# A change to a kernel

A Trainium2 kernel in Tile for eight cores. Each change is traced through the code before it is run; then its result is given, and at the end why.

## The inputs

From the reference program:

~~~python
D_MODEL = 2048
BATCH = 1
SEQ = 256
DEPTH = 1
PLE_DIM = 256
D_FF = ((8 * D_MODEL // 3 + 255) // 256) * 256
MIX_WIDTH = D_MODEL
GDN_HEAD_DIM = 128
GDN_WIDTH = MIX_WIDTH // 2
GDN_HEADS = GDN_WIDTH // GDN_HEAD_DIM
SSM_HEAD_DIM = 64
SSM_WIDTH = MIX_WIDTH - GDN_WIDTH
SSM_HEADS = SSM_WIDTH // SSM_HEAD_DIM
SSM_GROUPS = 2
SSM_STATE = 128
CONV_K = 4
CHUNK = 64
EPS = 1e-6
GDN_QKV_DIM = 3 * GDN_WIDTH
SSM_XBC_DIM = SSM_WIDTH + 2 * SSM_GROUPS * SSM_STATE
IN_SIZES = (GDN_QKV_DIM, GDN_WIDTH, GDN_HEADS, GDN_HEADS, SSM_WIDTH, SSM_XBC_DIM, SSM_HEADS)
IN_DIM = sum(IN_SIZES)
IN_SPLITS = tuple(int(s) for s in np.cumsum(IN_SIZES)[:-1])
kernel_name = 'hybrid_gdn_ssd_macaron_block'
~~~

The reference program's inputs, by name, type and shape, before any split over the cores:

~~~text
x: bfloat16 [1, 256, 2048]
p: bfloat16 [1, 1, 256, 256]
ffn1_norm: bfloat16 [1, 2048]
ffn1_w_gate: bfloat16 [1, 2048, 5632]
ffn1_w_up: bfloat16 [1, 2048, 5632]
ffn1_w_down: bfloat16 [1, 5632, 2048]
mix_norm: bfloat16 [1, 2048]
w_in: bfloat16 [1, 2048, 6688]
gdn_conv_w: bfloat16 [1, 4, 3072]
gdn_a_log: bfloat16 [1, 8]
gdn_dt_bias: bfloat16 [1, 8]
gdn_out_norm: bfloat16 [1, 128]
ssm_conv_w: bfloat16 [1, 4, 1536]
ssm_conv_b: bfloat16 [1, 1536]
ssm_a_log: bfloat16 [1, 16]
ssm_dt_bias: bfloat16 [1, 16]
ssm_d: bfloat16 [1, 16]
ssm_out_norm: bfloat16 [1, 1024]
w_out: bfloat16 [1, 2048, 2048]
ffn2_norm: bfloat16 [1, 2048]
ffn2_w_gate: bfloat16 [1, 2048, 5632]
ffn2_w_up: bfloat16 [1, 2048, 5632]
ffn2_w_down: bfloat16 [1, 5632, 2048]
ple_norm: bfloat16 [1, 2048]
ple_w_gate: bfloat16 [1, 2048, 2048]
ple_w_proj: bfloat16 [1, 256, 2048]
ple_post_norm: bfloat16 [1, 2048]
final_norm: bfloat16 [2048]
~~~

## The kernel

This version passes the check below.

~~~python
import concourse.bass as bass
from concourse import mybir
C = ("core_a", "core_b", "hbm")
BF = mybir.dt.bfloat16
F32 = mybir.dt.float32
I32 = mybir.dt.int32
ALU = mybir.AluOpType
ACT = mybir.ActivationFunctionType
G = [list(range(8))]
EPS = 1e-6
def input_shard_spec():
    return {
        "ffn1_w_gate": (None, None, C),
        "ffn1_w_up": (None, None, C),
        "ffn1_w_down": (None, C, None),
        "ffn2_w_gate": (None, None, C),
        "ffn2_w_up": (None, None, C),
        "ffn2_w_down": (None, C, None),
        "ple_w_gate": (None, None, C),
        "ple_w_proj": (None, None, C),
        "gdn_a_log": (None, C),
        "gdn_dt_bias": (None, C),
        "ssm_a_log": (None, C),
        "ssm_dt_bias": (None, C),
        "ssm_d": (None, C),
        "ssm_out_norm": (None, C),
    }
def kernel(tc, ins, outs):
    nc = tc.nc
    pools = []
    def pool(name, bufs=1, psum=False):
        p = (tc.psum_pool if psum else tc.sbuf_pool)(name=name, bufs=bufs)
        pools.append(p)
        return p.__enter__()
    cst = pool("cst")
    wp = pool("wp")
    act = pool("act")
    wk = pool("wk", bufs=2)
    w1 = pool("w1", bufs=1)
    acc = pool("acc", bufs=3, psum=True)
    sma = pool("sma", bufs=3, psum=True)
    smb = pool("smb", bufs=2, psum=True)
    half = [0]
    tf = pool("tf", bufs=3)
    bg = pool("bg", bufs=4)
    def accp(shape=(128, 512), dt=F32):
        return acc.tile(list(shape), dt, name="accp")
    def smp(shape=(128, 512), dt=F32):
        return (sma, smb)[half[0]].tile(list(shape), dt, name=f"smp{half[0]}")
    mm = nc.tensor.matmul
    nc.scalar.preload_act_table_set("natural_log_exp_and_others")
    V = nc.vector
    S = nc.scalar
    P = nc.gpsimd
    bias = cst.tile([128, 4], F32, name="bias")
    for i, v in enumerate((1.0, EPS, 128.0 * EPS * EPS)):
        V.memset(bias[:, i:i + 1], v)
    one, eps, eps2 = (bias[:, i:i + 1] for i in range(3))
    def rsq(out, in_, alpha, beta=eps):
        S.activation(out, in_, ACT.Ln, scale=alpha, bias=beta)
        S.activation(out, out, ACT.Exp, scale=-0.5)
    def sigmoid(out, in_):
        n = out.shape[0]
        V.tensor_scalar(out=out, in0=in_, scalar1=-43.0, scalar2=None, op0=ALU.max)
        S.activation(out, out, ACT.Exp, scale=-1.0)
        S.activation(out, out, ACT.Ln, bias=one[0:n])
        S.activation(out, out, ACT.Exp, scale=-1.0)
    wca = cst.tile([128, 6, 256], BF, name="wca")
    def load_wca(i, n):
        src = ins[n][:] if n == "final_norm" else ins[n][0]
        nc.sync.dma_start(out=wca[:, i, :], in_=src.rearrange("(c f) -> c f", f=256).unsqueeze(1).to_broadcast([8, 16, 256]))
    load_wca(0, "ffn1_norm")
    wq, wdmas, consts = [], [], []
    def wload(out, in_):
        wq.append((out, in_))
    def issue(n, after=None):
        for _ in range(min(n, len(wq))):
            out, in_ = wq.pop(0)
            d = nc.sync.dma_start(out=out, in_=in_)
            for dep in [after] if after else [w.ins.name for w in wdmas[-3:-2]]:
                tc.add_manual_dep(d.ins, dep, mybir.DependencyInfo(mybir.DependencyClass.Sync, mybir.DependencyReason.DATA), reason="pace")
            after = None
            wdmas.append(d)
            if len(wdmas) > 3:
                for _ in range(2):
                    if consts:
                        consts.pop(0)()
    def load_gu(l):
        tiles = []
        g, u = ins[f"ffn{l}_w_gate"][0], ins[f"ffn{l}_w_up"][0]
        for j, o, n, kk in ((0, 0, 256, 8), (1, 256, 448, 4)):
            t = wp.tile([128, 16, 2 * n], BF, name=f"gu{j}")
            for s, src in ((0, g), (1, u)):
                for k in range(0, 16, kk):
                    wload(t[:, k:k + kk, s * n:(s + 1) * n],
                          src[k * 128:(k + kk) * 128, o:o + n].rearrange("(k p) f -> p k f", p=128))
            tiles.append(t)
        return tiles
    def load_down(l):
        t = wp.tile([128, 6, 2048], BF, name="wd")
        d = ins[f"ffn{l}_w_down"][0]
        for k in range(5):
            wload(t[:, k, :], d[k * 128:(k + 1) * 128, :])
        wload(t[0:64, 5, :], d[640:704, :])
        return t
    gu1 = load_gu(1)
    wd1 = load_down(1)
    issue(1)
    pid_s = nc.sync.partition_id()
    xo = act.tile([128, 2, 256], BF, name="xo")
    for h in range(2):
        nc.sync.dma_start(out=xo[:, h, :],
                          in_=ins["x"][0, bass.ds(pid_s * 16 + h * 128, 16), :].rearrange("a (c f) -> c a f", f=256))
    issue(2)
    rows2 = cst.tile([32, 128], BF, name="rows2")
    cb = cst.tile([1, 3, 128], BF, name="cb")
    sc = cst.tile([128, 8], BF, name="sc")
    p_in = act.tile([128, 2, 256], BF, name="p_in", tag="t_p")
    wpj = wk.tile([128, 2, 256], BF, name="wpj", tag="sg")
    gs = pid_s // 4
    hsl, gsl = bass.ds(pid_s * 128, 128), bass.ds(gs * 128, 128)
    scw = ins["ssm_conv_w"][0]
    D = nc.sync.dma_start
    consts += [
        lambda: D(out=p_in[:], in_=ins["p"][0, 0].rearrange("(h p) f -> p h f", p=128)),
        lambda: D(out=wpj[:], in_=ins["ple_w_proj"][0].rearrange("(k p) f -> p k f", p=128)),
        lambda: load_wca(4, "ple_post_norm"),
        lambda: load_wca(1, "mix_norm"),
        lambda: D(out=rows2[12:16, :], in_=scw[:, hsl]),
        lambda: D(out=rows2[24:25, :], in_=ins["ssm_out_norm"][:, :]),
        lambda: D(out=rows2[25:26, :], in_=ins["gdn_out_norm"][:, :]),
    ]
    for s_ in range(3):
        consts.append(lambda s_=s_: D(out=rows2[s_ * 4:s_ * 4 + 4, :], in_=ins["gdn_conv_w"][0][:, s_ * 1024:(s_ + 1) * 1024][:, hsl]))
    for s_ in range(2):
        consts.append(lambda s_=s_: D(out=rows2[16 + s_ * 4:20 + s_ * 4, :], in_=scw[:, 1024 + s_ * 256:1280 + s_ * 256][:, gsl]))
    for c0, n, w in ((0, "gdn_a_log", 1), (1, "ssm_a_log", 2), (3, "gdn_dt_bias", 1), (4, "ssm_dt_bias", 2), (6, "ssm_d", 2)):
        consts.append(lambda c0=c0, n=n, w=w: D(out=sc[:, c0:c0 + w], in_=ins[n][0:1, :].to_broadcast([128, w])))
    consts += [
        lambda: D(out=cb[0:1, 0, :], in_=ins["ssm_conv_b"][:, hsl]),
        lambda: D(out=cb[0:1, 1, :], in_=ins["ssm_conv_b"][:, 1024:1280][:, gsl]),
        lambda: D(out=cb[0:1, 2, :], in_=ins["ssm_conv_b"][:, 1280:1536][:, gsl]),
        lambda: load_wca(2, "ffn2_norm"),
        lambda: load_wca(3, "ple_norm"),
        lambda: load_wca(5, "final_norm"),
    ]
    win = wp.tile([128, 16, 1056], BF, name="win", tag="win")
    W = ins["w_in"][0]
    wcols = [(0, pid_s * 128), (1, pid_s * 128 + 1024), (2, pid_s * 128 + 2048), (3, pid_s * 128 + 5136),
             (4, gs * 128 + 6160), (5, gs * 128 + 6416), (7, pid_s * 128 + 4112), (6, pid_s * 128 + 3072)]
    wload(win[:, :, 1024:1040], W[:, 4096:4112].rearrange("(k p) f -> p k f", p=128))
    wload(win[:, :, 1040:1056], W[:, 6672:6688].rearrange("(k p) f -> p k f", p=128))
    for i, o in wcols:
        for k in (0, 8):
            wload(win[:, k:k + 8, i * 128:(i + 1) * 128],
                  W[k * 128:(k + 8) * 128, bass.ds(o, 128)].rearrange("(k p) f -> p k f", p=128))
    wo = wp.tile([128, 2, 2048], BF, name="wo")
    for i in range(2):
        wload(wo[:, i, :], ins["w_out"][0][bass.ds(pid_s * 128 + i * 1024, 128), :])
    gu2 = load_gu(2)
    wd2 = load_down(2)
    wpl = wp.tile([128, 16, 256], BF, name="wpl", tag="win")
    for k in (0, 8):
        wload(wpl[:, k:k + 8, :], ins["ple_w_gate"][0][k * 128:(k + 8) * 128, :].rearrange("(k p) f -> p k f", p=128))
    identf = cst.tile([128, 128], F32, name="identf")
    V.memset(identf[:], 1.0)
    P.affine_select(out=identf[:], in_=identf[:], pattern=[[-1, 128]], compare_op=ALU.is_equal, fill=0.0, base=0, channel_multiplier=1)
    e16 = cst.tile([128, 16], F32, name="e16")
    V.tensor_reduce(out=e16[:], in_=identf[:].rearrange("p (r a) -> p a r", a=16), axis=mybir.AxisListType.X, op=ALU.add)
    e16f = cst.tile([128, 8, 16], F32, name="e16f")
    V.tensor_copy(e16f[:], e16[:].unsqueeze(1).to_broadcast([128, 8, 16]))
    ident = cst.tile([128, 128], BF, name="ident")
    V.tensor_copy(ident[:], identf[:])
    sel = cst.tile([128, 8, 8, 16], BF, name="sel")
    def late_constants1():
        V.memset(rows2[:], 0.0)
        V.memset(sel[:], 0.0)
        V.memset(ones[:], 1.0)
        V.memset(onesf[:], 1.0)
        V.memset(msk[:], 1.0)
        V.memset(cin[:, :, 0:3], 0.0)
        V.memset(bia4[:], 0.0)
        for c in range(8):
            V.tensor_copy(sel[:, c, c, :], e16[:])
        V.memset(um[:], 1.0)
        P.affine_select(out=um[:], in_=um[:], pattern=[[1, 128]], compare_op=ALU.is_ge, fill=0.0, base=0, channel_multiplier=-1)
        V.tensor_scalar(out=mneg[:, 0, :], in0=um[:], scalar1=-1.0, scalar2=1e30, op0=ALU.add, op1=ALU.mult)
        V.tensor_scalar(out=mneg[:, 1, :], in0=um[:], scalar1=1e30, scalar2=None, op0=ALU.mult)
        for i, n in ((0, 16), (1, 32), (2, 64)):
            nb = 128 // n
            P.affine_select(out=msk[:, i, :], in_=msk[:, i, :], pattern=[[-n, nb], [0, n]], compare_op=ALU.is_ge, fill=0.0, base=0, channel_multiplier=1)
            P.affine_select(out=msk[:, i, :], in_=msk[:, i, :], pattern=[[n, nb], [0, n]], compare_op=ALU.is_ge, fill=0.0, base=n - 1, channel_multiplier=-1)
        for i in (3, 2, 1):
            V.tensor_sub(msk[:, i, :], msk[:, i, :], msk[:, i - 1, :])
    def late_constants2():
        for j, o in ((0, pid_v), (1, pid_v * 2 + 16), (2, pid_v * 2 + 17)):
            V.tensor_copy(selm[:, j:j + 1], identf[0:32, bass.ds(o, 1)])
        V.tensor_scalar(out=selm[:, 3:4], in0=identf[0:32, bass.ds(pid_v + 8, 1)], scalar1=-1.0, scalar2=None, op0=ALU.mult)
        ps = smp((128, 32), BF)
        nc.tensor.transpose(ps[:], rows2[:], ident[0:32, 0:32])
        V.tensor_copy(pc[:], ps[:])
        for i in range(24):
            V.tensor_scalar(out=dg[:, i, :], in0=ident[:], scalar1=pc[:, i:i + 1], scalar2=None, op0=ALU.mult)
        V.tensor_copy(scf[:], sc[:])
        V.tensor_copy(bia4[:, 0:3], sc[:, 3:6])
        S.activation(nega[:], scf[:, 0:3], ACT.Exp)
        V.tensor_scalar(out=nega[:], in0=nega[:], scalar1=-1.0, scalar2=None, op0=ALU.mult)
        for r in range(2):
            V.tensor_copy(dsk[r * 64:(r + 1) * 64, :], scf[r * 64:(r + 1) * 64, 6 + r:7 + r])
    ones = cst.tile([128, 128], BF, name="ones")
    onesf = cst.tile([1, 128], F32, name="onesf")
    um = cst.tile([128, 128], F32, name="um")
    mneg = cst.tile([128, 2, 128], F32, name="mneg")
    msk = cst.tile([128, 4, 128], BF, name="msk")
    selm = cst.tile([32, 4], F32, name="selm")
    pc = cst.tile([128, 32], F32, name="pc")
    dg = cst.tile([128, 24, 128], BF, name="dg")
    scf = cst.tile([128, 8], F32, name="scf")
    bia4 = cst.tile([128, 4], F32, name="bia4")
    nega = cst.tile([128, 3], F32, name="nega")
    dsk = cst.tile([128, 1], F32, name="dsk")
    cin = cst.tile([128, 6, 259], BF, name="cin")
    def bcast(out, in_, stream, **pat):
        with tc.collective(replica_groups=G, shared_outs=[out], sems=1, stream=stream) as cc:
            cc.remote_dma_broadcast_einops(out, in_, remote_sem=cc.sems[0], **pat)
            cc.wait_inc(cc.sems[0], 16, acquire=[out])
    def val(g):
        while True:
            try:
                next(g)
            except StopIteration as e:
                return e.value
    def sumsq(h_ap, n=1):
        ss = wk.tile([128, n], F32, name=f"ss{n}")
        for i in range(n):
            junk = wk.tile([128, 256], BF, name="junk")
            S.activation(junk[:], h_ap if n == 1 else h_ap[:, i, :], ACT.Square, accum_out=ss[:, i:i + 1])
        yield
        pt = smp((128, n))
        mm(pt[:], e16f[:].rearrange("p r a -> p (r a)"), ss[:], start=True, stop=True)
        rstd = wk.tile([128, n], F32, name=f"rstd{n}")
        rsq(rstd[:], pt[:], 1.0 / 2048)
        return rstd
    def norm_ag(hc, ni, h, dst):
        rstd = val(sumsq(hc))
        y = wk.tile([128, 256], BF, name="y")
        V.scalar_tensor_tensor(out=y[:], in0=hc, scalar=rstd[:], in1=wca[:, ni, :], op0=ALU.mult, op1=ALU.mult)
        yield
        half[0] = h
        pt = smp((128, 2, 128), BF)
        for hh in range(2):
            nc.tensor.transpose(pt[:, hh, :], y[:, hh * 128:(hh + 1) * 128], ident[:])
        own = wk.tile([128, 16, 16], BF, name="own")
        V.tensor_copy(own[:].rearrange("p (c hh) a -> p hh c a", hh=2), pt[:].rearrange("p hh (c a) -> p hh c a", a=16))
        bcast(dst[:, h], own[:], "AB"[h], repeat="R p k a -> S p R k a")
    def norm_ag2(hc, ni, dst):
        rstd = val(sumsq(hc, 2))
        own = wk.tile([128, 2, 16, 16], BF, name="own2", tag="dec")
        for h in range(2):
            y = wk.tile([128, 256], BF, name="y")
            V.scalar_tensor_tensor(out=y[:], in0=hc[:, h, :], scalar=rstd[:, h:h + 1], in1=wca[:, ni, :], op0=ALU.mult, op1=ALU.mult)
            pt = smp((128, 2, 128), BF)
            for hh in range(2):
                nc.tensor.transpose(pt[:, hh, :], y[:, hh * 128:(hh + 1) * 128], ident[:])
            cp = V.tensor_copy(own[:, h].rearrange("p (c hh) a -> p hh c a", hh=2), pt[:].rearrange("p hh (c a) -> p hh c a", a=16))
        bcast(dst[:], own[:], "A", repeat="R p h k a -> S p h R k a")
        return cp
    def ffn(gu, yT, halves, hid, fts):
        h0, n = halves[0], len(halves)
        N = 128 * n
        tsl = slice(h0 * 128, h0 * 128 + N)
        def rhs(kt):
            if n == 2:
                return yT[:, :, :, kt, :].rearrange("p h r a -> p (h r) a")
            return yT[:, h0, :, kt, :]
        for ft in fts:
            t, nn, o = (gu[0], 256, ft * 128) if ft < 2 else (gu[1], 448, (ft - 2) * 128)
            if ft < 5:
                pgu = accp((128, 2, N)) if n == 1 else accp((128, 2, 256))
                for s in range(2):
                    for kt in range(16):
                        mm(pgu[:, s, :], t[:, kt, s * nn + o:s * nn + o + 128], rhs(kt), start=kt == 0, stop=kt == 15)
                    if s == 0:
                        yield
                pg, pu, M = pgu[:, 0, :], pgu[:, 1, :], 128
            else:
                pgu = accp((128, N))
                for kt in range(16):
                    for s in range(2):
                        mm(pgu[s * 64:(s + 1) * 64, :], t[:, kt, s * nn + o:s * nn + o + 64], rhs(kt), start=kt == 0, stop=kt == 15)
                pg, pu, M = pgu[0:64, :], pgu[64:128, :], 64
            th = tf.tile([128, 256], F32, name="th", tag="tf")
            sigmoid(th[0:M, 0:N], pg)
            V.tensor_tensor(out=th[0:M, 0:N], in0=th[0:M, 0:N], in1=pg, op=ALU.mult)
            V.tensor_tensor(out=hid[0:M, ft, tsl], in0=th[0:M, 0:N], in1=pu, op=ALU.mult)
            yield
    def partial(h, n, ops, part):
        po = accp()
        for i, (l, r) in enumerate(ops):
            mm(po[:], l, r, start=i == 0, stop=i == len(ops) - 1)
        if n % 2:
            V.tensor_copy(part[:, n * 512:(n + 1) * 512], po[:])
        else:
            S.copy(part[:, n * 512:(n + 1) * 512], po[:])
    def down(wd, hid, h, part, n):
        ks = [128] * 5 + [64]
        partial(h, n, [(hid[0:K, ft, h * 128:(h + 1) * 128], wd[0:K, ft, n * 512:(n + 1) * 512]) for ft, K in enumerate(ks)], part)
    def send(part, h):
        rc = bg.tile([128, 2048], BF, name="rc", tag="big")
        bcast(rc[:], part[:], "AB"[h], rearrange="R (S a) f -> S (R a) f")
        return rc
    def new_part():
        return bg.tile([128, 2048], BF, name="part", tag="big")
    def reduce_norm(rc, scale, hold, hnew, ni, h, dst):
        half[0] = h
        pr = smp((128, 256))
        for c in range(8):
            mm(pr[:], sel[:, c].rearrange("p c a -> p (c a)"), rc[:, c * 256:(c + 1) * 256], start=c == 0, stop=c == 7)
        V.scalar_tensor_tensor(out=hnew, in0=pr[:], scalar=scale, in1=hold, op0=ALU.mult, op1=ALU.add)
        yield
        half[0] = h
        yield from norm_ag(hnew, ni, h, dst)
    def run(g):
        for _ in g:
            pass
    un = act.tile([128, 2, 256], F32, name="un")
    ur = act.tile([128, 2, 256], BF, name="ur", tag="t_p")
    def ple1():
        pT = wk.tile([128, 2, 2, 128], BF, name="pT", tag="dec")
        pt = smp((128, 2, 2, 128), BF)
        for k in range(2):
            for h in range(2):
                nc.tensor.transpose(pt[:, k, h, :], p_in[:, h, k * 128:(k + 1) * 128], ident[:])
        V.tensor_copy(pT[:], pt[:])
        uo = wk.tile([128, 2, 256], BF, name="uo", tag="dec")
        pu = smp((128, 2, 256))
        for h in range(2):
            for k in range(2):
                mm(pu[:, h, :], pT[:, k, h, :], wpj[:, k, :], start=k == 0, stop=k == 1)
        S.copy(uo[:], pu[:])
        bcast(ur[:], uo[:], "B", rearrange="R (S a) h f -> S (R a) h f")
    def ple2():
        ru = yield from sumsq(ur[:], 2)
        for h in range(2):
            V.scalar_tensor_tensor(out=un[:, h, :], in0=ur[:, h, :], scalar=ru[:, h:h + 1], in1=wca[:, 4, :], op0=ALU.mult, op1=ALU.mult)
    Sg = act.tile([128, 128], BF, name="Sg")
    Ss = act.tile([128, 128], BF, name="Ss")
    h2 = act.tile([128, 2, 256], F32, name="h2")
    st = [{}, {}]
    h1 = act.tile([128, 2, 256], F32, name="h13")
    yT2 = act.tile([128, 2, 8, 16, 16], BF, name="yTb")
    def scalars(h):
        pz = smp((32, 128))
        for kt in range(16):
            mm(pz[:], win[:, kt, 1024:1056], yT2[:, h, :, kt, :], start=kt == 0, stop=kt == 15)
        abT = w1.tile([32, 128], F32, name="abT")
        V.tensor_copy(abT[:], pz[:])
        yield
        pab = smp((128, 4))
        mm(pab[:], abT[:], selm[:], start=True, stop=True)
        yield
        xi = wk.tile([128, 4], F32, name="xi")
        V.tensor_tensor(out=xi[:], in0=pab[:], in1=bia4[:], op=ALU.add)
        sp = wk.tile([128, 4], F32, name="sp")
        V.scalar_tensor_tensor(out=sp[:], in0=xi[:], scalar=-1.0, in1=xi[:], op0=ALU.mult, op1=ALU.min)
        S.activation(sp[:], sp[:], ACT.Exp)
        S.activation(sp[:], sp[:], ACT.Ln, bias=one)
        V.scalar_tensor_tensor(out=sp[:], in0=xi[:], scalar=0.0, in1=sp[:], op0=ALU.max, op1=ALU.add)
        bet = wk.tile([128, 1], F32, name="bet")
        S.activation(bet[:], sp[:, 3:4], ACT.Exp, scale=-1.0)
        g3 = wk.tile([128, 3], F32, name="g3")
        V.tensor_tensor(out=g3[:], in0=sp[:, 0:3], in1=nega[:], op=ALU.mult)
        g3b = tf.tile([128, 3, 128], F32, name="g3b", tag="tf")
        V.tensor_copy(g3b[:], g3[:].unsqueeze(2).to_broadcast([128, 3, 128]))
        pgc = smp((128, 4, 128))
        for r in range(3):
            mm(pgc[:, r, :], g3b[:, r, :], um[:], start=True, stop=True)
        mm(pgc[:, 3, 0:3], um[:], g3[:], start=True, stop=True)
        yield
        gc = wk.tile([128, 3], F32, name="gc")
        V.tensor_copy(gc[:], pgc[:, 3, 0:3])
        aT = tf.tile([128, 4, 128], F32, name="aT", tag="tf")
        for r, q, m in ((3, 0, 1), (0, 0, 0), (1, 1, 0), (2, 2, 0)):
            V.scalar_tensor_tensor(out=aT[:, r, :], in0=pgc[:, q, :], scalar=gc[:, q:q + 1], in1=mneg[:, m, :], op0=ALU.subtract, op1=ALU.add)
        dec = wk.tile([128, 4, 128], BF, name="dec")
        S.activation(dec[:, 3, :], aT[:, 3, :], ACT.Exp, scale=-1.0)
        S.activation(dec[:, 0:3, :], aT[:, 0:3, :], ACT.Exp)
        ex = wk.tile([128, 3], F32, name="ex")
        eR = None
        if h == 0:
            V.tensor_tensor(out=ex[:], in0=pgc[:, 0:3, 127], in1=gc[:], op=ALU.subtract)
            S.activation(ex[:], ex[:], ACT.Exp)
        else:
            S.activation(ex[:], gc[:], ACT.Exp)
            eR = w1.tile([128, 3, 128], BF, name="eR")
            S.activation(eR[:], pgc[:, 0:3, :], ACT.Exp)
        st[h].update(dt=sp, bet=bet, dec=dec, ex=ex, eR=eR)
    def proj(h, b):
        pp = accp((128, 3, 128))
        for i in range(3):
            f = b * 3 + i
            for kt in range(16):
                mm(pp[:, i, :], win[:, kt, f * 128:(f + 1) * 128], yT2[:, h, :, kt, :], start=kt == 0, stop=kt == 15)
            yield
        S.copy(cin[:, b * 3:b * 3 + 3, 3 + h * 128:131 + h * 128], pp[:])
    def conv(h, b):
        pcv = smp((128, 3, 128))
        for i in range(3):
            f = b * 3 + i
            for t in range(4):
                mm(pcv[:, i, :], dg[:, f * 4 + t, :], cin[:, f, h * 128 + t:h * 128 + t + 128], start=t == 0, stop=t == 3 and b == 0)
            if b == 1:
                mm(pcv[:, i, :], cb[0:1, i, :], ones[0:1, :], start=False, stop=True)
        th = tf.tile([128, 3, 128], F32, name="thc", tag="tf")
        sigmoid(th[:], pcv[:])
        o = wk.tile([128, 3, 128], BF, name=f"s2{b}")
        V.tensor_tensor(out=o[:], in0=th[:], in1=pcv[:], op=ALU.mult)
        st[h]["AB"[b]] = o
        yield
    def gates(h):
        pz = accp((128, 2, 128))
        for i in (1, 0):
            for kt in range(16):
                mm(pz[:, i, :], win[:, kt, (6 + i) * 128:(7 + i) * 128], yT2[:, h, :, kt, :], start=kt == 0, stop=kt == 15)
            yield
        sg = wk.tile([128, 2, 128], F32, name="sg", tag="sg")
        sigmoid(sg[:], pz[:])
        V.tensor_tensor(out=sg[:], in0=sg[:], in1=pz[:], op=ALU.mult)
        st[h]["sg"] = sg
    def gdn1(h):
        d = st[h]
        sA, dec, ex, bet = d["A"], d["dec"], d["ex"], d["bet"]
        sq = wk.tile([128, 2, 128], BF, name="sq")
        V.tensor_tensor(out=sq[:, 1, :], in0=sA[:, 1, :], in1=sA[:, 1, :], op=ALU.mult)
        pn = smp((128, 1))
        mm(pn[:], sq[:, 1, :], ones[:, 0:1], start=True, stop=True)
        pk = smp((128, 2, 128))
        mm(pk[:], sA[:, 1, :], sA[:, 0:2, :], start=True, stop=True)
        pT2 = smp((128, 2, 128), BF)
        nc.tensor.transpose(pT2[:, 0, :], sA[:, 1, :], ident[:])
        nc.tensor.transpose(pT2[:, 1, :], sA[:, 2, :], ident[:])
        yield
        rk = wk.tile([128, 1], F32, name="rk")
        rsq(rk[:], pn[:], 1.0)
        beta = wk.tile([128, 2], F32, name="beta")
        V.tensor_scalar(out=beta[:, 0:1], in0=bet[:], scalar1=rk[:], scalar2=rk[:], op0=ALU.mult, op1=ALU.mult)
        L = wk.tile([128, 128], BF, name="L")
        V.scalar_tensor_tensor(out=L[:], in0=pk[:, 1, :], scalar=beta[:, 0:1], in1=dec[:, 3, :], op0=ALU.mult, op1=ALU.mult)
        V.tensor_scalar(out=beta[:, 1:2], in0=bet[:], scalar1=rk[:], scalar2=None, op0=ALU.mult)
        d.update(sq=sq, beta=beta, L=L, pk=pk, pT2=pT2)
    def gdn2(h):
        d = st[h]
        sA, dec, ex, beta, sq, pk = d["A"], d["dec"], d["ex"], d["beta"], d["sq"], d["pk"]
        QT = wk.tile([128, 128], BF, name="QT")
        V.tensor_tensor(out=QT[:], in0=pk[:, 0, :], in1=dec[:, 0, :], op=ALU.mult)
        pT2 = d["pT2"]
        kd = wk.tile([128, 128], BF, name="kd")
        if h == 0:
            V.tensor_scalar(out=kd[:], in0=pT2[:, 0, :], scalar1=ex[:, 0:1], scalar2=None, op0=ALU.mult)
        else:
            V.tensor_scalar(out=kd[:], in0=pT2[:, 0, :], scalar1=ex[:, 0:1], scalar2=beta[:, 0:1], op0=ALU.mult, op1=ALU.mult)
        vb = wk.tile([128, 128], BF, name="vb")
        V.tensor_scalar(out=vb[:], in0=pT2[:, 1, :], scalar1=beta[:, 1:2], scalar2=None, op0=ALU.mult)
        V.scalar_tensor_tensor(out=sq[:, 0, :], in0=sA[:, 0, :], scalar=128.0 * 128.0 * EPS, in1=sA[:, 0, :], op0=ALU.mult, op1=ALU.mult)
        d.update(QT=QT, kd=kd, vb=vb)
        if h == 1:
            qd = w1.tile([128, 128], BF, name="qd")
            V.tensor_tensor(out=qd[:], in0=sA[:, 0, :], in1=d["eR"][:, 0, :], op=ALU.mult)
            d["qd"] = qd
    def ssm1(h):
        d = st[h]
        sB, dec, ex, dt, sg = d["B"], d["dec"], d["ex"], d["dt"], d["sg"]
        pT2 = smp((128, 2, 128), BF)
        nc.tensor.transpose(pT2[:, 0, :], sB[:, 0, :], ident[:])
        if h == 0:
            nc.tensor.transpose(pT2[:, 1, :], sB[:, 1, :], ident[:])
        xt = wk.tile([128, 2, 64], BF, name="xt")
        V.tensor_copy(xt[:].rearrange("p r f -> p (r f)"), pT2[:, 0, :])
        if h == 0:
            Bt = w1.tile([128, 128], BF, name="Bt")
            V.tensor_copy(Bt[:], pT2[:, 1, :])
            xd = w1.tile([128, 2, 64], BF, name="xd")
            for r in range(2):
                V.tensor_scalar(out=xd[:, r, :], in0=pT2[:, 0, r * 64:(r + 1) * 64], scalar1=ex[:, 1 + r:2 + r], scalar2=dt[:, 1 + r:2 + r], op0=ALU.mult, op1=ALU.mult)
        pcb = smp((128, 128))
        mm(pcb[:], sB[:, 1, :], sB[:, 2, :], start=True, stop=True)
        yield
        M = wk.tile([128, 2, 128], BF, name="M")
        for r in range(2):
            V.scalar_tensor_tensor(out=M[:, r, :], in0=dec[:, 1 + r, :], scalar=dt[:, 1 + r:2 + r], in1=pcb[:], op0=ALU.mult, op1=ALU.mult)
        py = smp((128, 128))
        if h == 1:
            Cd = w1.tile([128, 2, 128], BF, name="Cd")
            V.tensor_tensor(out=Cd[:], in0=d["eR"][:, 1:3, :], in1=sB[:, 2, :].unsqueeze(1).to_broadcast([128, 2, 128]), op=ALU.mult)
        for r in range(2):
            rr = slice(r * 64, (r + 1) * 64)
            mm(py[rr, :], xt[:, r, :], M[:, r, :], start=True, stop=h == 0)
            if h == 1:
                mm(py[rr, :], Ss[:, rr], Cd[:, r, :], start=False, stop=True)
        if h == 0:
            pst = smp((128, 128))
            mm(pst[:], Bt[:], xd[:].rearrange("p r f -> p (r f)"), start=True, stop=True)
            S.copy(Ss[:], pst[:])
        yield
        yo = wk.tile([128, 128], F32, name="yo")
        V.scalar_tensor_tensor(out=yo[:], in0=sB[:, 0, :], scalar=dsk[:], in1=py[:], op0=ALU.mult, op1=ALU.add)
        V.tensor_tensor(out=yo[:], in0=yo[:], in1=sg[:, 1, :], op=ALU.mult)
        y2 = wk.tile([128, 128], BF, name="y2")
        S.activation(y2[:], yo[:], ACT.Square)
        pyy = smp((1, 128))
        mm(pyy[:], ones[:, 0:1], y2[:], start=True, stop=True)
        sr = w1.tile([1, 128], F32, name="sr")
        V.tensor_copy(sr[:], pyy[:])
        qa = bg.tile([1, 8, 128], F32, name="qa", tag="big")
        bcast(qa[:], sr[:], "AB"[h], repeat="R p f -> S p R f")
        d.update(yo=yo, qa=qa)
        yield
    def ssm2(h):
        d = st[h]
        yo, qa = d["yo"], d["qa"]
        gq = w1.tile([1, 128], F32, name="gq")
        V.tensor_reduce(out=gq[:], in_=qa[:, bass.ds((pid_v // 4) * 4, 4), :].rearrange("p r f -> p f r"), axis=mybir.AxisListType.X, op=ALU.add)
        prs = smp((128, 128))
        mm(prs[:], onesf[:], gq[:], start=True, stop=True)
        rs = tf.tile([128, 128], F32, name="rs", tag="tf")
        rsq(rs[:], prs[:], 1.0 / 512)
        yS = wk.tile([128, 128], BF, name="yS")
        V.scalar_tensor_tensor(out=yS[:], in0=yo[:], scalar=pc[:, 24:25], in1=rs[:], op0=ALU.mult, op1=ALU.mult)
        d["yS"] = yS
        yield
    def inverse(h):
        d = st[h]
        L = d["L"]
        pP = smp((128, 128), BF)
        nc.tensor.transpose(pP[:], L[:], ident[:])
        yield
        PP = wk.tile([128, 2, 128], BF, name=f"PP{h}")
        V.tensor_tensor(out=PP[:, 1, :], in0=L[:], in1=msk[:, 0, :], op=ALU.mult)
        V.tensor_tensor(out=PP[:, 0, :], in0=pP[:], in1=msk[:, 0, :], op=ALU.mult)
        pq = smp((128, 4, 128))
        mm(pq[:, 2, :], PP[:, 1, :], PP[:, 0, :], start=True, stop=True)
        mm(pq[:, 3, :], PP[:, 0, :], PP[:, 1, :], start=True, stop=True)
        yield
        X = wk.tile([128, 2, 128], BF, name=f"X{h}")
        V.tensor_tensor(out=X[:], in0=ident[:].unsqueeze(1).to_broadcast([128, 2, 128]), in1=PP[:], op=ALU.subtract)
        PP = wk.tile([128, 2, 128], BF, name=f"PP{h}")
        V.tensor_copy(PP[:], pq[:, 2:4, :])
        Lm = wk.tile([128, 3, 128], BF, name="Lm")
        for k in range(3):
            pq = smp((128, 4, 128))
            if k < 2:
                mm(pq[:, 2, :], PP[:, 1, :], PP[:, 0, :], start=True, stop=True)
                mm(pq[:, 3, :], PP[:, 0, :], PP[:, 1, :], start=True, stop=True)
            mm(pq[:, 0, :], X[:, 1, :], PP[:, 0, :], start=True, stop=True)
            mm(pq[:, 1, :], PP[:, 0, :], X[:, 1, :], start=True, stop=True)
            yield
            if k < 2:
                PP = wk.tile([128, 2, 128], BF, name=f"PP{h}")
                S.copy(PP[:], pq[:, 2:4, :])
            Xn = wk.tile([128, 2, 128], BF, name=f"X{h}")
            V.tensor_tensor(out=Xn[:], in0=pq[:, 0:2, :], in1=X[:], op=ALU.add)
            X = Xn
            V.tensor_tensor(out=Lm[:, k, :], in0=msk[:, k + 1, :], in1=L[:], op=ALU.mult)
        for l in range(1, 4):
            pY = smp((128, 128))
            mm(pY[:], Lm[:, l - 1, :], X[:, 0, :], start=True, stop=True)
            yield
            Y = wk.tile([128, 128], BF, name="Y")
            S.copy(Y[:], pY[:])
            px = smp((128, 2, 128))
            mm(px[:, 0, :], X[:, 1, :], Y[:], start=True, stop=True)
            nx = 2 if l < 3 else 1
            if nx == 2:
                mm(px[:, 1, :], Y[:], X[:, 1, :], start=True, stop=True)
            yield
            Xn = wk.tile([128, 2, 128], BF, name=f"X{h}")
            V.tensor_tensor(out=Xn[:, 0:nx, :], in0=X[:, 0:nx, :], in1=px[:, 0:nx, :], op=ALU.subtract)
            X = Xn
        d["XT"] = X
    def gdn3(h):
        d = st[h]
        XT, vb, kd, QT, sg, sq = d["XT"][:, 0, :], d["vb"], d["kd"], d["QT"], d["sg"], d["sq"]
        u = wk.tile([128, 128], BF, name="u")
        pu_ = smp((128, 128))
        po = smp((128, 128))
        if h == 0:
            mm(pu_[:], XT, vb[:], start=True, stop=True)
            yield
            V.tensor_copy(u[:], pu_[:])
            mm(po[:], u[:], QT[:], start=True, stop=True)
            pS = smp((128, 128))
            mm(pS[:], kd[:], u[:], start=True, stop=True)
            yield
            S.copy(Sg[:], pS[:])
        else:
            pw = smp((128, 128))
            mm(pw[:], kd[:], XT, start=True, stop=True)
            yield
            nw = w1.tile([128, 128], BF, name="nw")
            V.tensor_scalar(out=nw[:], in0=pw[:], scalar1=-1.0, scalar2=None, op0=ALU.mult)
            mm(pu_[:], XT, vb[:], start=True, stop=False)
            mm(pu_[:], nw[:], Sg[:], start=False, stop=True)
            mm(po[:], Sg[:], d["qd"][:], start=True, stop=False)
            yield
            V.tensor_copy(u[:], pu_[:])
            mm(po[:], u[:], QT[:], start=False, stop=True)
            yield
        so = wk.tile([128, 128], BF, name="so")
        S.activation(so[:], po[:], ACT.Square)
        og = tf.tile([128, 128], F32, name="og", tag="tf")
        V.scalar_tensor_tensor(out=og[:], in0=po[:], scalar=pc[:, 25:26], in1=sg[:, 0, :], op0=ALU.mult, op1=ALU.mult)
        pso = smp((128, 128))
        mm(pso[:], ones[:], sq[:, 0, :], start=True, stop=False)
        mm(pso[:], ones[:], so[:], start=False, stop=True)
        yield
        ro = tf.tile([128, 128], F32, name="ro", tag="tf")
        rsq(ro[:], pso[:], 1.0 / 128, eps2)
        oG = wk.tile([128, 128], BF, name="oG")
        V.tensor_tensor(out=oG[:], in0=og[:], in1=ro[:], op=ALU.mult)
        d["oG"] = oG
    def out_proj(h):
        d = st[h]
        part = new_part()
        for n in range(4):
            c = slice(n * 512, (n + 1) * 512)
            partial(h, n, [(d["yS"][:], wo[:, 1, c]), (d["oG"][:], wo[:, 0, c])], part)
            if n % 2:
                yield
        rc[h] = send(part, h)
    def downs(wd, hid, h):
        part = new_part()
        for n in range(4):
            down(wd, hid, h, part, n)
            if n < 3:
                yield
        rc[h] = send(part, h)
        yield
    def ple_gate(h):
        pg = accp((128, 2, 128))
        for i in range(2):
            for kt in range(16):
                mm(pg[:, i, :], wpl[:, kt, i * 128:(i + 1) * 128], yT4[:, h, :, kt, :], start=kt == 0, stop=kt == 15)
            if i == 0:
                yield
        tg = tf.tile([128, 2, 128], F32, name="tg", tag="tf")
        sigmoid(tg[:], pg[:])
        yield
        ptg = smp((128, 2, 128))
        for i in range(2):
            nc.tensor.transpose(ptg[:, i, :], tg[:, i, :], identf[:])
        gb = wk.tile([128, 256], BF, name="gb", tag="s20")
        V.tensor_copy(gb[:], ptg[:].rearrange("p i f -> p (i f)"))
        gr = wk.tile([128, 256], BF, name="gr", tag="s21")
        bcast(gr[:], gb[:], "AB"[h], rearrange="R (S a) f -> S (R a) f")
        yield
        h4 = tf.tile([128, 256], F32, name="h4", tag="tf")
        V.tensor_tensor(out=h4[:], in0=gr[:], in1=un[:, h, :], op=ALU.mult)
        V.tensor_tensor(out=h4[:], in0=h4[:], in1=h3[:, h, :], op=ALU.add)
        rf = yield from sumsq(h4[:])
        fo = wk.tile([128, 256], BF, name="fo", tag="own")
        V.scalar_tensor_tensor(out=fo[:], in0=h4[:], scalar=rf[:], in1=wca[:, 5, :], op0=ALU.mult, op1=ALU.mult)
        fa = bg.tile([128, 8, 256], BF, name="fa", tag="big")
        bcast(fa[:], fo[:], "AB"[h], repeat="R p f -> S p R f")
        o = outs[0][0, h * 128:(h + 1) * 128, :].rearrange("(r a) (c f) -> c a r f", a=16, f=256)
        for c in range(8):
            (nc.sync, nc.scalar)[c % 2].dma_start(out=o[c], in_=fa[c * 16:(c + 1) * 16, :, :])
    rc = [None, None]
    def on(h, *gens):
        for g in gens:
            while True:
                half[0] = h
                try:
                    next(g)
                except StopIteration:
                    break
                yield
    def step(g):
        next(g)
        yield
    def take(g, n=1):
        for _ in range(n):
            if next(g, g) is g:
                return False
        return True
    def call(f, *a):
        f(*a)
        yield from ()
    def chain(*gens):
        for g in gens:
            yield from g
    def renorm(h, scale, hold, hnew, ni, dst):
        yield from reduce_norm(rc[h], scale, hold[:, h, :], hnew[:, h, :], ni, h, dst)
    h3 = act.tile([128, 2, 256], F32, name="h13")
    yT1 = act.tile([128, 2, 8, 16, 16], BF, name="yTa")
    hid1 = act.tile([128, 6, 256], BF, name="hid")
    with tc.manual_schedule(engines={mybir.EngineType.PE}):
        cp = norm_ag2(xo, 0, yT1)
        pid_v = nc.vector.partition_id()
        late_constants1()
        issue(len(wq), after=cp.ins.name)
        ple1()
        run(ffn(gu1, yT1, (0, 1), hid1, (0, 1)))
        g = ple2()
        next(g)
        run(ffn(gu1, yT1, (0, 1), hid1, (2,)))
        run(g)
        run(ffn(gu1, yT1, (0, 1), hid1, (3,)))
        late_constants2()
        run(ffn(gu1, yT1, (0,), hid1, (4, 5)))
        run(on(0, downs(wd1, hid1, 0)))
        run(ffn(gu1, yT1, (1,), hid1, (4, 5)))
        gA = on(0, renorm(0, 0.5, xo, h1, 1, yT2))
        dB = on(1, downs(wd1, hid1, 1))
        take(gA)
        take(dB)
        take(gA)
        take(dB)
        run(gA)
        run(dB)
        gB = on(1, renorm(1, 0.5, xo, h1, 1, yT2))
        sA_ = on(0, scalars(0))
        take(sA_)
        pA = on(0, proj(0, 0), proj(0, 1))
        take(pA, 3)
        take(gB)
        take(sA_)
        take(pA)
        take(gB)
        take(sA_)
        take(pA)
        run(gB)
        run(pA)
        run(on(0, conv(0, 0)))
        run(on(0, gates(0)))
        run(on(0, conv(0, 1)))
        run(sA_)
        yT3 = act.tile([128, 2, 8, 16, 16], BF, name="yTa")
        main = on(0, gdn1(0), call(gdn2, 0), inverse(0), gdn3(0), out_proj(0))
        sB_ = scalars(1)
        fill = chain(on(0, ssm1(0)),
                     on(1, step(sB_), proj(1, 0), step(sB_)), on(0, ssm2(0)), on(1, step(sB_), proj(1, 1), sB_, conv(1, 0), gates(1), conv(1, 1),
                        gdn1(1), call(gdn2, 1), inverse(1), gdn3(1), out_proj(1)))
        while take(main):
            take(fill)
        hid2 = act.tile([128, 6, 256], BF, name="hid")
        yT4 = act.tile([128, 2, 8, 16, 16], BF, name="yTb")
        main, gA = fill, on(0, renorm(0, 1.0, h1, h2, 2, yT3))
        fA = on(0, ffn(gu2, yT3, (0,), hid2, range(6)), downs(wd2, hid2, 0))
        fill = chain(on(1, ssm1(1)), gA, on(1, ssm2(1)), fA)
        while take(main):
            take(fill)
        take(fill, 3)
        gB = on(1, renorm(1, 1.0, h1, h2, 2, yT3))
        while take(gB):
            take(fill)
        run(fill)
        fB = on(1, ffn(gu2, yT3, (1,), hid2, range(6)), downs(wd2, hid2, 1))
        take(fB, 3)
        gA = on(0, renorm(0, 0.5, h2, h3, 3, yT4))
        while take(gA):
            take(fB)
        take(fB, 3)
        eA = on(0, ple_gate(0))
        while take(eA):
            take(fB, 2)
        run(fB)
        run(on(1, renorm(1, 0.5, h2, h3, 3, yT4), ple_gate(1)))
    for p in reversed(pools):
        p.__exit__(None, None, None)
~~~

## The check

Each version is built for the chip and then run in the instruction-level simulator with its race detector on. The run must end, and the outputs must be finite and agree with the reference within bounds. A version can fail by a data race, a semaphore race, a deadlock, NaN or inf, wrong values, a read of memory that it has not written, or a refusal by the build. The simulator fills memory that was never written with NaN and refuses most reads of bytes that still belong to an earlier tile. Tile gives a tile its slot at its first write; tiles of one tag take their slots in the order in which the code first writes them, while other ready work may be reordered; a deadlock over slots is found when the kernel is built. The race detector takes semaphore waits and drains, with what follows from them, as order. Queue order serves between TensorE's matmuls and transposes, except in the row-tile case below; on another engine it does not order a compute instruction's write after an earlier compute instruction's read, whatever the distance. It also counts as data races, when nothing orders them, two engines on one PSUM bank and 32-partition quadrant, reads included; two matmuls from different row tiles of one tiling mode into one bank and quadrant; and two Pool instructions in which different Q7 cores both read or both write the same 16 partitions, the cores being counted from each operand's start partition. A wait on an engine's compute instruction covers its earlier compute instructions. Most reads of SBUF or PSUM bytes last written under another tensor's name are refused, padding included.

## Change 1, to the kernel above

~~~diff
--- before.py
+++ after.py
@@ -200,7 +200,7 @@
         nc.tensor.transpose(ps[:], rows2[:], ident[0:32, 0:32])
         V.tensor_copy(pc[:], ps[:])
         for i in range(24):
-            V.tensor_scalar(out=dg[:, i, :], in0=ident[:], scalar1=pc[:, i:i + 1], scalar2=None, op0=ALU.mult)
+            P.tensor_scalar(out=dg[:, i, :], in0=ident[:], scalar1=pc[:, i:i + 1], scalar2=0.0, op0=ALU.mult, op1=ALU.add)
         V.tensor_copy(scf[:], sc[:])
         V.tensor_copy(bia4[:, 0:3], sc[:, 3:6])
         S.activation(nega[:], scf[:, 0:3], ACT.Exp)
@@ -719,21 +719,22 @@
         run(dB)
         gB = on(1, renorm(1, 0.5, xo, h1, 1, yT2))
         sA_ = on(0, scalars(0))
+        cA0, cA1 = on(0, conv(0, 0)), on(0, conv(0, 1))
+        pA = on(0, proj(0, 0), proj(0, 1), gates(0))
         take(sA_)
-        pA = on(0, proj(0, 0), proj(0, 1))
-        take(pA, 3)
-        take(gB)
+        take(pA, 4)
+        run(cA0)
         take(sA_)
         take(pA)
         take(gB)
+        take(pA)
         take(sA_)
+        take(gB)
+        run(cA1)
         take(pA)
         run(gB)
+        run(sA_)
         run(pA)
-        run(on(0, conv(0, 0)))
-        run(on(0, gates(0)))
-        run(on(0, conv(0, 1)))
-        run(sA_)
         yT3 = act.tile([128, 2, 8, 16, 16], BF, name="yTa")
         main = on(0, gdn1(0), call(gdn2, 0), inverse(0), gdn3(0), out_proj(0))
         sB_ = scalars(1)
@@ -746,9 +747,14 @@
         yT4 = act.tile([128, 2, 8, 16, 16], BF, name="yTb")
         main, gA = fill, on(0, renorm(0, 1.0, h1, h2, 2, yT3))
         fA = on(0, ffn(gu2, yT3, (0,), hid2, range(6)), downs(wd2, hid2, 0))
-        fill = chain(on(1, ssm1(1)), gA, on(1, ssm2(1)), fA)
+        fill = chain(on(1, ssm1(1)), on(1, ssm2(1)), fA)
+        n = 0
         while take(main):
-            take(fill)
+            n += 1
+            if n in (3, 5, 7):
+                take(gA)
+            else:
+                take(fill)
         take(fill, 3)
         gB = on(1, renorm(1, 1.0, h1, h2, 2, yT3))
         while take(gB):
~~~

### Trace

1. The diff, in order.
 - Hunk 1 (`late_constants2`): the 24 writes of `dg[:, i, :]` move from `V` to `P`, with `scalar2=0.0`, `op1=ALU.add`. Touches SBUF `dg`, `ident`, `pc`.
 - Hunk 2 (first half-0 mixer section): `cA0`, `cA1` become separate generators, `gates(0)` is appended to `pA`, and the takes of `sA_`, `pA`, `gB`, `cA0`, `cA1` are reordered. Touches `cin`, `st[0]`, tags `accp`, `smp0`, `smp1`, `thc`, `sg`.
 - Hunk 3 (second loop): `gA` leaves the `fill` chain and is taken at n = 3, 5, 7. Touches `rc[0]`, `h2`, `yT3`, the `smp0`/`smp1` tags and the placement of `fA`.

2. Hunk 1: are the operands legal on the Pool engine? `dg`, `ident` and `pc` are all `cst` tiles in SBUF. The Trainium skill's PSUM page bars GpSimd from PSUM, and the PSUM tile `ps` is still read by `V.tensor_copy(pc[:], ps[:])`. Each Pool core reads and writes only its own 16 partitions, since every operand starts at partition 0. The numbers are unchanged, as adding 0.0 keeps each product. The dependencies from `ident` and `pc`, and onward to the conv matmuls, are tracked per tile. Nothing fails here.

3. Hunk 3: does `gA` finish before `fA` reads `yT3[:, 0]`? The first loop's `main` yields 1 (`gdn1`) + 11 (`inverse`: 1 + 1 + 3 + 6) + 3 (`gdn3(0)`) + 2 (`out_proj`) = 17, so `fill` is taken 17 times.
 The `fill` yields run: `ssm1(0)` to 3, a step 4, `proj(1, 0)` 7, a step 8, `ssm2(0)` 9, a step 10, `proj(1, 1)` 13, `conv(1, 0)` 14, `gates(1)` 16, `conv(1, 1)` 17. So `st[1]` holds A, B, sg and dec when the second loop begins, and `rc[0]` was set when `main` ended.

4. The rest of `main` yields 1 + 11 + 4 + 2 = 18, so n runs 1 to 18. `gA` needs three nexts: `h2` then a yield, `y` then a yield, then the transposes and `bcast`. These fall at n = 3, 5, 7. `fill` runs `ssm1(1)` at n = 1, 2, 4, `ssm2(1)` at 6, and enters `fA` at 8, after the broadcast traced at 7. The suspicion of an early read of `yT3` closes there.
 `fA` has 11 + 4 = 15 yields. Eleven are used by n = 18 and three more by `take(fill, 3)`. The `send` falls in the `gB` loop, and `rc[0]` is set before the later `gA = on(0, renorm(0, 0.5, h2, h3, 3, yT4))` starts.

5. Hunk 3, `smb` with two slots: can `py` of `ssm1(1)`, now read by `yo` only at n = 4, block `pq`? At n = 4 `inverse` first traces `V.tensor_copy(PP[:], pq[:, 2:4, :])`, and the pq of n = 3 has no later reader, so its slot can serve the next `pq`. The read of `py` needs no later matmul either, and VectorE is not under the manual schedule. `gA` uses `sma`, because `on(0, ...)` sets `half[0] = 0`. No slot cycle appears.

6. Hunk 2: count the nexts of `pA = on(0, proj(0, 0), proj(0, 1), gates(0))`. `proj` yields after each of its three `i`, inside the loop. The line `S.copy(cin[:, b * 3:b * 3 + 3, 3 + h * 128:131 + h * 128], pp[:])` stands after the loop, so it is traced only by the next that follows the third yield.
 `take(pA, 4)`: nexts 1 to 3 give b = 0, i = 0, 1, 2. Next 4 traces the copy of `cin[:, 0:3, 3:131]`, ends `proj(0, 0)`, and runs b = 1, i = 0.

7. `run(cA0)` is `conv(0, 0)`. It reads `cin[:, f, t:t + 128]` for f = 0, 1, 2 and t = 0..3, that is columns 0 to 130. Columns 0:3 come from `V.memset(cin[:, :, 0:3], 0.0)` and 3:131 from the copy just traced. All written, under the same tile name.

8. What has `proj(0, 1)` done by `run(cA1)`? After `take(pA, 4)` the list has: `take(sA_)`, `take(pA)` (b = 1, i = 1), `take(gB)`, `take(pA)` (b = 1, i = 2, stopping at the third yield), `take(sA_)`, `take(gB)`, `run(cA1)`. Only then comes another `take(pA)`. So the copy for b = 1, into `cin[:, 3:6, 3:131]`, has not been traced when `conv(0, 1)` is.

9. What does `conv(0, 1)` read? Here b = 1, so f = 3, 4, 5, with `mm(pcv[:, i, :], dg[:, f * 4 + t, :], cin[:, f, h * 128 + t:h * 128 + t + 128], ...)` at h = 0. For t = 0 it reads columns 0 to 127, of which only 0, 1, 2 were written by the memset. For t = 3 it reads columns 3 to 130, none of them written.
 Could another line have filled them? `cin` is one `cst` tile. Its writers are the memset and the copy in `proj`. The only `proj` copy traced before is b = 0, which covers f 0:3. `proj(1, 0)` and `proj(1, 1)` come later and write columns 131:259.

10. Could reordering place the copy before the matmuls? The dependency follows trace order: the matmul reads are traced first, so the later `S.copy` becomes a write after read and must wait for them. PE is also under `manual_schedule`, which keeps the conv matmuls where they are written. The read of unwritten bytes is thus certain on every schedule.
 The old order had `run(pA)` before `run(on(0, conv(0, 1)))`. That completed the b = 1 copy, and it is what the move has lost.

11. Remaining places in hunk 2. `gates(0)` sets `sg` when `run(pA)` drains it, and `run(sA_)` sets `dec` and `ex` before `gdn1(0)` starts. The three nexts of `gB` are two takes plus `run(gB)`, completing `yT2[:, 1]` before `scalars(1)`. These hold.

12. Weighing: hunks 1 and 3 close. In hunk 2, `conv(0, 1)` multiplies `cin[:, 3:6, 3:131]` before anything has written it. With memory filled with NaN, the consequence would be NaN in `pcv`, `st[0]["B"]` and all that follows. The first fault met is the read of never-written SBUF itself, so the forecast is a failure by an unwritten read, with NaN as its secondary form.

Verdict before the run: it reads memory that it has not written, or goes out of bounds (chance of passing: 3 in 100).

### Result

The version read memory that it had not written, or went out of bounds.

~~~text
concourse.bass_interp.WorkerFailure: Worker process crashed during simulation: 2 (exit code 1), 3 (exit code 1), 4 (exit code 1), 5 (exit code 1), 6 (exit code 1), 7 (exit code 1)
Worker 2 raised RuntimeError: Attempt to read data for sbuf tensor cin_175 (id: 40) accessed memory that's partially uninitialized
(The other workers' errors are in this exception's `raised`, and on stderr.)
~~~

## Trying a fix

Steps 8 to 10 found this fault. Worker 2's "partially uninitialized" cin_175 fits cin[:, 3:6] in conv(0, 1), with only columns 0:3 set. The seventh next of pA, which traces the b = 1 copy, must precede run(cA1); no other printed conv call precedes its copy.

~~~diff
--- before.py
+++ after.py
@@ -731,6 +731,6 @@
         take(sA_)
         take(gB)
+        take(pA)
         run(cA1)
-        take(pA)
         run(gB)
         run(sA_)
~~~

The seventh next of pA traces the S.copy into cin[:, 3:6, 3:131] and then the i = 1 matmuls of gates(0), so conv(0, 1) reads columns 0 to 130 all written. The gate tile pz stays open across the conv, but accp has three slots and pcv lies in sma. The remaining risk is a slot or race fault in hunk 1 or 3 that the crash hid; the recount shows none. Chance of passing: 88 in 100.

The patched version passed the check.

The pass confirms that the b = 1 copy now comes before `conv(0, 1)`; the patched version was not run on a chip. The patch cures the fault and adds no surplus order. It gives up only the place of `conv(0, 1)` ahead of the i = 1 matmuls of `gates(0)`; the i = 0 matmuls still follow. Hunks 1 and 3 passed only together with the rest.

## Why change 1 failed

The deciding rule is that dependencies follow the order in which the code issues its instructions: a copy issued after the matmuls that read its bytes waits behind those reads, and cannot supply them. In the first kernel `run(pA)` stood before both convs, so both copies of `cin` were issued first. A chip would be harmed too: the convolution would take whatever bytes lay in SBUF (not run).

The trace in hindsight. The forecast was right. Steps 6 and 8 decided it, by placing the copy after the third yield and counting the `pA` nexts before `run(cA1)`; step 9 gave the columns and step 10 ruled out a rescue by reordering. Step 1 has one slip, on which nothing rests: `thc` is a tile's name, and its tag is `tf`. Recounted: 17 and 18 yields of `main`, 15 of `fA`, `gA` at n = 3, 5, 7. The patched version keeps the Pool `dg` writes and the early `gA`, so the doubts closed in steps 2 to 5 also end well in the simulator.

To carry over. When generators are interleaved anew, count the nexts that reach each write, above all one placed after a generator's last yield, and check that this next is traced before the first consumer of those bytes.
